# A change to a kernel

A Trainium2 kernel in raw Bass. Each change is traced through the code before it is run; then its result is given, and at the end why.

## The inputs

From the reference program:

~~~python
D_MODEL = 2048
BATCH = 1
SEQ = 1024
DEPTH = 1
DEC_BATCH = 8
DEC_SEQ = 1
PAST_LEN = 256
PAGE_SIZE = 128
SSM_WIDTH = D_MODEL // 2
SSM_GROUP_SIZE = 16
SSM_GROUPS = SSM_WIDTH // SSM_GROUP_SIZE
SSM_STATE = 64
DT_MIN = 1e-3
DT_MAX = 1e-1
SB_HEAD_DIM = 128
SB_WIDTH = D_MODEL // 2
SB_HEADS = SB_WIDTH // SB_HEAD_DIM
SB_SCALE = 1.0 / math.sqrt(SB_HEAD_DIM)
SB_BIAS_LO = -7.0
SB_BIAS_HI = -5.0
Q_BLOCK = 128
RMS_EPS = 1e-6
SPLITS = (SSM_WIDTH, 2 * SSM_WIDTH, 2 * SSM_WIDTH + SB_WIDTH, 2 * SSM_WIDTH + 2 * SB_WIDTH,
          2 * SSM_WIDTH + 3 * SB_WIDTH, 2 * SSM_WIDTH + 4 * SB_WIDTH,
          2 * SSM_WIDTH + 4 * SB_WIDTH + D_MODEL)
N_IN = 2 * SSM_WIDTH + 4 * SB_WIDTH + 2 * D_MODEL
kernel_name = 'hybrid_s5_stickbreaking_gated_step'
~~~

The reference program's inputs, by name, type and shape:

~~~text
x_prompt: float32 [1, 1024, 2048]
x_sample: float32 [8, 1, 2048]
cache_k: float32 [1, 20, 128, 8, 128]
cache_v: float32 [1, 20, 128, 8, 128]
state_ssm_re: float32 [1, 8, 64, 64]
state_ssm_im: float32 [1, 8, 64, 64]
page_table: int32 [8, 2]
norm_g: float32 [1, 2048]
w_in: float32 [1, 2048, 10240]
ssm_A_re: float32 [1, 64, 64]
ssm_A_im: float32 [1, 64, 64]
ssm_log_dt: float32 [1, 64]
ssm_B_re: float32 [1, 64, 64, 16]
ssm_B_im: float32 [1, 64, 64, 16]
ssm_C_re: float32 [1, 64, 16, 64]
ssm_C_im: float32 [1, 64, 16, 64]
ssm_D: float32 [1, 1024]
glu_w: float32 [1, 1024, 1024]
glu_b: float32 [1, 1024]
sb_bias: float32 [1, 8]
w_branch_a: float32 [1, 1024, 2048]
w_branch_b: float32 [1, 1024, 2048]
w_out: float32 [1, 2048, 2048]
norm_f: float32 [2048]
~~~

## The kernel

This version passes the check below. Parts that the changes do not touch are left out, as marked.

~~~python
import math
import numpy as np
import concourse.bass as bass
from concourse import mybir
F32 = mybir.dt.float32
F32R = mybir.dt.float32r
I32 = mybir.dt.int32
ALU = mybir.AluOpType
ACT = mybir.ActivationFunctionType
AX = mybir.AxisListType
P = 128
D_MODEL, SEQ, NEW = 2048, 1024, 8
TOK = SEQ + NEW
WIDTH = D_MODEL // 2
HEADS, HEAD = 8, 128
GROUPS, GC, STATE = 64, 16, 64
N_PAGES, PAGE = 2, 128
KT = D_MODEL // P
CK = 8
FT = WIDTH // P
NB = 3
NC = TOK // NB
CH = 8
NCH = SEQ // CH
HG = 4
EPS = 1e-6
SCALE = 1.0 / math.sqrt(HEAD)
NEG = -1e30
WORK = 10400
POOL_HALF = 133
DVE_A = 24
PRIMED = 1
TILES = 10
CHUNKS = 2 * TILES
PTS = 8 * TILES
U, ZA, GB0, Q, K, V, ZB, GB1, GA0, GA1 = range(TILES)
def weight_column(tile, i):
    at = {U: 0, ZA: 1, Q: 2, K: 3, V: 4, ZB: 5}
    if tile in at:
        return at[tile] * WIDTH + i * P
    base = 6 * WIDTH + (D_MODEL if tile in (GB0, GB1) else 0)
    return base + i * 2 * P + (P if tile in (GA1, GB1) else 0)
class Carve:
    def __init__(self, buf):
        self.buf, self.at = buf, 0
    def take(self, cols, parts=P):
        a = self.buf[0:parts, self.at:self.at + cols]
        self.at += cols
        assert self.at <= WORK, self.at
        return a
class Chain:
    def __init__(self, eng, sem, base=0):
        self.eng, self.sem, self.base, self.n = eng, sem, base, 0
    def __call__(self, *instructions):
        for ins in instructions:
            self.n += 1
            ins.then_inc(self.sem, 1)
        self.eng.wait_ge(self.sem, self.base + self.n)
def build(stack, nc, x_prompt, x_sample, cache_k, cache_v, st_re, st_im, page_table, norm_g, w_in, A_re, A_im, log_dt,
          B_re, B_im, C_re, C_im, Dw, glu_w, glu_b, sb_bias, w_a, w_b, w_out, norm_f,
          y_prompt, y_sample, k_prompt, v_prompt, k_sample, v_sample, re_prompt, im_prompt, re_sample, im_sample):
    def sb(name, shape, dt=F32):
        return nc.alloc_sbuf_tensor(name, shape, dt)
    def sem(name):
        return nc.alloc_semaphore(name)
    def dram(name, shape):
        return nc.dram_tensor(name, shape, F32, kind="Internal").ap()
    XH, XL = sb("x_high", [P, KT, TOK], F32R), sb("x_low", [P, KT, TOK], F32R)
# ... lines 69 to 73 left out
    ident = sb("ident", [P, P])
    negid = sb("neg_ident", [64, 64])
    cmask = sb("causal_mask", [P, P])
    tab = sb("s5_tables", [P, 7, GROUPS])
    dcol, bias_all, glub = sb("d_col", [P, FT]), sb("sb_bias_all", [P, HEADS]), sb("glu_b", [P, FT])
# ... lines 79 to 86 left out
    acc = [nc.alloc_psum_tensor(f"acc{s}", [P, NB, 512], F32) for s in range(2)]
    side = nc.alloc_psum_tensor("side", [P, 2, 512], F32)
    side_flat = side[:, :, :].rearrange("p a b -> p (a b)")
# ... lines 90 to 116 left out
    PT = [v_flat[:, 256 * n:256 * n + 256] for n in range(4)]
    CR = c.take(P, 64)
    SR = c.take(HG * P, NEW).rearrange("p (g s) -> p g s", g=HG)
    SO = SR
# ... lines 121 to 126 left out
    ysT = c.take(P, NEW)
    fs = c.take(2 * P, HG)
    fo = c.take(P, HG)
    pw = c.take(12 * HG)
    c = Carve(work)
    qT, kT, vT = c.take(TOK), c.take(TOK), c.take(TOK)
    wT = vT[:, 0:SEQ]
    vtok = c.take(SEQ)
    zb = [c.take(SEQ) for _ in range(2)]
    ktok = zb[1]
    lk, rl = c.take(SEQ), c.take(SEQ)
    szb = c.take(TOK)
    smp = c.take(3 * P, NEW)
    c = Carve(work)
    sz = [c.take(TOK) for _ in range(2)]
    ysum = c.take(TOK)
    kv_flat = c.take(2 * N_PAGES * WIDTH)
    kv = [kv_flat[:, b * 2 * WIDTH:(b + 1) * 2 * WIDTH] for b in range(2)]
    qbc = [c.take(WIDTH) for _ in range(2)]
# ... lines 146 to 149 left out
    yin = [kv_flat[:, n * TOK:(n + 1) * TOK] for n in range(2)]
    ozin = [kv_flat[:, n * SEQ:(n + 1) * SEQ] for n in range(4)]
    c = Carve(work)
    ga, gb = [c.take(TOK) for _ in range(2)], [c.take(TOK) for _ in range(2)]
    MI = 6
# ... lines 155 to 180 left out
    at_in, v_tr, vtok_ready, k_tr, ktok_ready, new_tr, new_ready, kv_sent = [sem(s) for s in
        ("attn_in", "v_tr", "vtok_ready", "k_tr", "ktok_ready", "new_tr", "new_ready", "kv_sent")]
    sc_mm, z_ready, lr_ready, l_ready, arg_ready, w_ready, w_tr, wt_ready, pv_mm, oz_ready, oz_sent, szb_ready = [sem(s) for s in
        ("score_mm", "z_ready", "lr_ready", "log_ready", "arg_ready", "w_ready", "w_tr", "wt_ready", "pv_mm", "oz_ready",
         "oz_sent", "szb_ready")]
# ... lines 186 to 205 left out
    def f32(ap):
        return ap.bitcast(F32)
    def acc_v(s, n=NC, banks=NB):
        return acc[s][:, 0:banks, 0:n]
    def tok3(ap):
        return ap.rearrange("p (b n) -> p b n", b=NB)
    @block.sync
    def _(sp):
        for s in (oz_sent, kv_sent, at_in, st_sent, stage_sent[0], stage_sent[1]):
            sp.sem_inc(s, PRIMED)
        def load_chunk(src, k0, col, m, b):
            sp.dma_start(rawf[b], src[k0 * P:(k0 + CK) * P, col].rearrange("(k p) n -> p k n", p=P)).then_inc(raw_loaded[b], 16)
        sp.dma_start(gb_bc, norm_g[0:1, :].to_broadcast([P, D_MODEL])).then_inc(consts_in, 16)
        for b in range(2):
# ... lines 220 to 224 left out
        sp.dma_start(glub[:, :], glu_b[0].rearrange("(f p) -> p f", p=P), allow_slow_non_contiguous=True).then_inc(consts_in, 16)
        sp.dma_start(bias_all[:, :], sb_bias[0:1, :].to_broadcast([P, HEADS])).then_inc(consts_in, 16)
        for b in range(NEW):
            sp.dma_start(bias64[b * HEADS:(b + 1) * HEADS, :], sb_bias.rearrange("a h -> h a")).then_inc(consts_in, 16)
# ... lines 229 to 239 left out
        def phase_a(i, last):
            if not last:
# ... lines 242 to 247 left out
                sp.lower_val((i + 1) * 128 * 4)
            def ahead(cn):
                sp.wait_ge(lo_ready, i * CHUNKS + cn + 1)
                b = cn % 2
                if cn + 2 < CHUNKS:
                    t = (cn + 2) // 2
                    load_chunk(w_in[0], b * CK, bass.ds(weight_column(t, i), P), 0, b)
                elif not last:
                    load_chunk(w_in[0], b * CK, bass.ds(weight_column(U, i + 1), P), 0, b)
                else:
                    load_chunk(glu_w[0], 0, slice(b * P, (b + 1) * P), 0, b)
            def send(t):
                n = (ZA, GB0, Q, K, V, GB1, GA0, GA1).index(t)
                s, m = n % 2, n // 2
                sp.wait_ge(stage_ready[s], i * 4 + m + 1 + PRIMED)
                if t == Q:
                    sp.wait_ge(at_in, i * 48 + PRIMED)
                dst = {ZA: lambda: t_sza[bass.ds(i, 1)], Q: lambda: t_qkv[0:1], K: lambda: t_qkv[1:2],
                       V: lambda: t_qkv[2:3], GB0: lambda: t_sgb[bass.ds(2 * i, 1)],
                       GB1: lambda: t_sgb[bass.ds(2 * i + 1, 1)], GA0: lambda: t_sga[bass.ds(2 * i, 1)],
                       GA1: lambda: t_sga[bass.ds(2 * i + 1, 1)]}[t]()
                sp.dma_start(dst.rearrange("a p n -> (a p) n"), stage[s][:, :]).then_inc(stage_sent[s], 16)
            def s5_params(hf):
                if hf == 0:
                    sp.wait_ge(oz_sent, i * 16 + PRIMED)
                    sp.wait_ge(kv_sent, i * 80 + PRIMED)
                else:
                    sp.wait_ge(ha_ready, i * 2 + 1)
                    sp.wait_ge(seeded, i * 2 + 1)
                    sp.wait_ge(st_sent, i * 128 + 64 + PRIMED)
                g0 = i * (2 * HG) + hf * HG
                Bv = [x[0, bass.ds(g0, HG)].rearrange("g n c -> n g c") for x in (B_re, B_im)]
                Cv = [x[0, bass.ds(g0, HG)].rearrange("g c n -> (g c) n") for x in (C_re, C_im)]
                Sv = [x[0, :, bass.ds(g0, HG), :] for x in (st_re, st_im)]
                sp.dma_start(BcX[0:64], Bv[0]).then_inc(s5_in, 16)
                sp.dma_start(BcX[64:128], Bv[1]).then_inc(s5_in, 16)
                sp.dma_start(BmX[0:64], Bv[1]).then_inc(s5_in, 16)
                sp.dma_start(BmX[64:128], Bv[0]).then_inc(s5_in, 16)
                sp.dma_start(CR[:, 0:64], Cv[0]).then_inc(s5_in, 16)
                sp.dma_start(CR[:, 64:128], Cv[1]).then_inc(s5_in, 16)
                sp.dma_start(SR[:, :, 0:64], Sv[0]).then_inc(s5_in, 16)
                sp.dma_start(SR[:, :, 64:128], Sv[1]).then_inc(s5_in, 16)
            def toeplitz(hf):
                sp.wait_ge(kt_ready, i * 2 + hf + 1)
                sp.wait_ge(kt_pad, i * 2 + hf + 1)
                for tau in range(CH):
                    sp.dma_start(Toep[tau * GC:(tau + 1) * GC], Kt[:, :, tau * GC:(tau + CH) * GC]).then_inc(toep_in, 16)
            def s5_states(hf):
                g0 = i * (2 * HG) + hf * HG
                sp.wait_ge(fin_ready, i * 2 + hf + 1)
                for part, out in ((0, re_prompt), (1, im_prompt)):
                    sp.dma_start(out[0, 0, bass.ds(g0, HG), :], fo[:, part * 64:(part + 1) * 64]).then_inc(st_sent, 16)
                sp.wait_ge(ys_ready, i * 2 + hf + 1)
                for part, out in ((0, re_sample), (1, im_sample)):
                    sp.dma_start(out[0, :, bass.ds(g0, HG), :], SO[:, :, part * 64:(part + 1) * 64]).then_inc(st_sent, 16)
            def s5_out():
                sp.wait_ge(yt_ready, 2 * i + 2)
                sp.dma_start(t_y[bass.ds(i, 1)].rearrange("a p n -> (a p) n"), xy).then_inc(y_sent, 16)
            def attn_load():
                sp.wait_ge(y_sent, (i + 1) * 16)
                sp.wait_ge(st_sent, (i + 1) * 128 + PRIMED)
                sp.wait_ge(stage_sent[0], i * 64 + 48 + PRIMED)
                sp.wait_ge(stage_sent[1], i * 64 + 32 + PRIMED)
                for n, dst in enumerate((qT, kT, vT)):
                    sp.dma_start(dst, t_qkv[n]).then_inc(at_in, 16)
            def kv_out():
                for ready, src, out in ((vtok_ready, vtok, v_prompt), (ktok_ready, ktok, k_prompt)):
                    sp.wait_ge(ready, i + 1)
                    sp.dma_start(out[0, 0].rearrange("(b p) h d -> p b h d", p=P)[:, :, bass.ds(i, 1), :].rearrange("p b h d -> p b (h d)"),
                                 src.rearrange("p (b d) -> p b d", b=8)).then_inc(kv_sent, 16)
                sp.wait_ge(new_ready, i + 1)
                sp.dma_start(t_qs[:, bass.ds(i * P, P)], smp[:, 0:P]).then_inc(kv_sent, 16)
                for n, out in ((1, k_sample), (2, v_sample)):
                    sp.dma_start(out[0, :, 0, bass.ds(i, 1), :].rearrange("b h d -> b (h d)"), smp[:, n * P:(n + 1) * P]).then_inc(kv_sent, 16)
            def oz_out():
                sp.wait_ge(oz_ready, i * 8 + 8 + PRIMED)
                sp.dma_start(t_oz[bass.ds(i, 1)].rearrange("a p n -> (a p) n"), szb[:, 0:SEQ]).then_inc(oz_sent, 16)
            for cn in range(CHUNKS):
                ahead(cn)
                if cn % 2 == 1 and cn > 1 and cn // 2 - 1 not in (U, ZB):
                    send(cn // 2 - 1)
                if cn == 0:
                    s5_params(0)
                if cn == 4:
                    toeplitz(0)
                if cn == 6:
                    s5_states(0)
                    s5_params(1)
                if cn == 9:
                    toeplitz(1)
                if cn == 11:
                    s5_states(1)
                    s5_out()
                if cn == 13:
                    attn_load()
                if cn == 15:
                    kv_out()
            oz_out()
            send(GA1)
        with sp.Fori(0, FT - 1) as i:
            phase_a(i, False)
        phase_a(FT - 1, True)
        sp.wait_ge(oz_sent, FT * 16 + PRIMED)
        sp.wait_ge(kv_sent, FT * 80 + PRIMED)
        sp.wait_ge(y_sent, FT * 16)
        for s in range(2):
# ... lines 354 to 365 left out
        def load_pages(cache, b, sems):
            for n in range(N_PAGES):
                page = sp.value_load(pages[0:1, b * N_PAGES + n:b * N_PAGES + n + 1], min_val=0,
                                     max_val=cache.shape[1] - 1)
                sp.dma_start(kv[b % 2][:, n * WIDTH:(n + 1) * WIDTH],
                             cache[0, bass.ds(page, 1)].rearrange("a t h d -> (a t) (h d)")).then_inc(sems[b % 2], 16)
# ... lines 372 to 432 left out
        def out_weights(base, j, wrap):
            for b2 in range(2):
                for b in range(2):
                    sp.wait_ge(lo_ready, base + 4 * j + 2 * b2 + b + 1)
                    if wrap is None or b2 == 0:
                        load_chunk(w_out[0], b * CK, bass.ds((2 * j + b2 + 1) * P, P), 0, b)
                    elif wrap:
                        load_chunk(w_out[0], b * CK, slice(0, P), 0, b)
        for half in range(2):
# ... lines 442 to 449 left out
                sp.wait_ge(h_norm, 4 * half + blk + 1)
                sp.dma_start(y_prompt[0, (4 * half + blk) * P:(4 * half + blk + 1) * P, :], h[:, blk, :]).then_inc(y_out, 16)
        sp.wait_ge(y_out, 8 * 16)
        sp.dma_start(h[0:NEW, 0, :], x_sample.rearrange("b o n -> (b o) n")).then_inc(x_res, 16)
        sp.wait_ge(h_norm, 9)
        sp.dma_start(y_sample.rearrange("b o n -> (b o) n"), h[0:NEW, 0, :]).then_inc(y_out, 16)
        sp.wait_ge(y_out, 9 * 16)
        sp.wait_ge(kv_sent, FT * 80 + PRIMED)
        sp.wait_ge(st_sent, FT * 128 + PRIMED)
    SEED, BT, KM, PQ, YM, YS = (3, 22), (8, 30), (13, 32), (15, 34), (18, 37), (19, 38)
    XJ, UG, US, YT = 10, 11, 12, 40
    VT, KTR, NTR, SC0 = 52, 53, 54, 55
    SC = tuple(SC0 if q == 0 else 56 + 3 * (q - 1) for q in range(8))
    WT = tuple(57 + 3 * q for q in range(8))
    PV = tuple(58 + 3 * q if q < 7 else 79 for q in range(8))
    STAGED = (ZA, GB0, Q, K, V, GB1, GA0, GA1)
    def stage_of(t):
        n = STAGED.index(t)
        return n % 2, n // 2
    @block.scalar
    def _(act):
        for s in (stage_ready[0], stage_ready[1], o_ready[0], o_ready[1]):
            act.sem_inc(s, PRIMED)
        def norm_block(b, r16, done, rows, dst):
            act.wait_ge(x_in[b], r16)
            act.wait_ge(x_scaled, done + PRIMED)
            nc.scalar.activation(xsq[0:rows, :], xin[b][0:rows, :], ACT.Square, accum_out=stat[0:rows, 0:1]).then_inc(x_sq, 1)
            act.wait_ge(x_var, done + 1)
            nc.scalar.activation(stat[0:rows, 2:3], stat[0:rows, 1:2], ACT.Sqrt).then_inc(x_std, 1)
            for q in range(4):
                act.wait_ge(x_tr, done * 4 + q + 1)
                src = acc[q % 2][:, q // 2, :].rearrange("p (k t) -> p k t", k=4)[:, :, 0:rows]
                nc.scalar.copy(XH[:, 4 * q:4 * q + 4, dst], src).then_inc(x_hi, 1)
        with act.Fori(0, 4) as r:
            for b in range(2):
                norm_block(b, 16 * r + 16, 2 * r + b, P, bass.ds(r * (2 * P) + b * P, P))
        norm_block(0, 80, 8, NEW, slice(SEQ, TOK))
        act.wait_ge(raw_loaded[0], 16)
        nc.scalar.copy(hi[0][:, :, :], raw[0][:, :, :]).then_inc(hi_ready, 1)
# ... lines 489 to 507 left out
        def split_hi(b, loaded, used):
            act.wait_ge(raw_loaded[b], loaded)
            act.wait_ge(chunk_used, used + PRIMED)
            nc.scalar.copy(hi[b][:, :, :], raw[b][:, :, :]).then_inc(hi_ready, 1)
        with act.Fori(0, FT) as i:
            for p in range(PTS):
# ... lines 514 to 542 left out
                if p == XJ:
                    act.wait_ge(xj_mm, i + 1)
                    for tau in range(CH):
                        last = nc.scalar.copy(xy[:, 0:SEQ].rearrange("p (g t c) -> p t g c", g=8, t=CH)[:, tau],
                                              side_flat[:, tau * P:(tau + 1) * P].rearrange("p (g c) -> p g c", g=8))
                    last.then_inc(xj_ready, 1)
                if p == UG:
                    act.wait_ge(ug_mm, i + 1)
                    nc.scalar.copy(Ug, side_flat.rearrange("p (g j) -> p g j", g=8)).then_inc(ug_ready, 1)
                if p == US:
                    act.wait_ge(us_mm, i + 1)
                    nc.scalar.copy(Us, side[0:GC, 0, 0:64].rearrange("p (g b) -> p g b", g=8)).then_inc(us_ready, 1)
                if p == VT:
                    act.wait_ge(v_tr, i + 1)
                    nc.scalar.copy(vtok, side_flat).then_inc(vtok_ready, 1)
                if p == KTR:
                    act.wait_ge(k_tr, i + 1)
                    nc.scalar.copy(ktok, side_flat).then_inc(ktok_ready, 1)
                if p == NTR:
                    act.wait_ge(new_tr, i + 1)
                    nc.scalar.copy(smp, side[0:NEW, 0, 0:3 * P]).then_inc(new_ready, 1)
                for qb in range(8):
                    w = P * (qb + 1)
                    if p == WT[qb] - 1:
                        act.wait_ge(arg_ready, 8 * i + qb + 1 + PRIMED)
                        nc.scalar.activation(zb[qb % 2][:, 0:w], zb[qb % 2][:, 0:w], ACT.Exp).then_inc(w_ready, 1)
                    if p == WT[qb]:
                        act.wait_ge(w_tr, 8 * i + qb + 1)
                        nc.scalar.copy(wT[:, 0:w], side_flat[:, 0:w]).then_inc(wt_ready, 1)
                for qb in range(8):
                    w = P * (qb + 1)
                    if p == SC[qb]:
                        act.wait_ge(lr_ready, 8 * i + qb + 1)
                        nc.scalar.activation(lk[:, 0:w], lk[:, 0:w], ACT.Exp).then_inc(act_chain, 1)
# ... lines 577 to 607 left out
        for t in range(HEADS):
            act.wait_ge(oz_in[t % 4], 16 * (t // 4 + 1))
            nc.scalar.copy(XH[:, t, 0:SEQ], ozin[t % 4])
            if t == 0:
                act.wait_ge(ozs_ready, 1)
            nc.scalar.copy(XH[:, t, SEQ:TOK], ozs[:, t * NEW:(t + 1) * NEW]).then_inc(xa_ready, 1)
        with act.Fori(0, KT // 2) as j:
            for n in range(4):
# ... lines 616 to 633 left out
        def scale_rows(half):
            act.wait_ge(h_var, half + 1)
            nc.scalar.activation(stat[:, 2:6], hvar, ACT.Sqrt).then_inc(h_std, 1)
            act.wait_ge(h_rstd, half + 1)
            for blk in range(4):
                nc.scalar.mul(h[:, blk, :], h[:, blk, :], rstd4[:, blk:blk + 1]).then_inc(h_scaled, 1)
# ... lines 640 to 651 left out
    def _(pool):
        nc.gpsimd.memset(zero1[:, :], 0.0).then_inc(pool_chain, 1)
        nc.gpsimd.memset(ident[:, :], 0.0).then_inc(pool_chain, 1)
        nc.gpsimd.memset(negid[:, :], 0.0).then_inc(pool_chain, 1)
        nc.gpsimd.memset(cmask[:, :], 0.0).then_inc(pool_chain, 1)
        pool.wait_ge(pool_chain, 4)
        nc.gpsimd.affine_select(out=ident[:, :], in_=ident[:, :], compare_op=ALU.not_equal, fill=1.0, base=0,
# ... lines 659 to 663 left out
        PER = 2 * POOL_HALF
# ... lines 665 to 677 left out
                def wide(a, n):
                    return pwv[:, a, :].unsqueeze(2).broadcast_to([P, HG, n])
# ... lines 680 to 693 left out
                def square(cr, ci):
                    a, b = pwv[:, cr, :], pwv[:, ci, :]
                    step(nc.gpsimd.tensor_tensor(pwv[:, 7, :], a, a, ALU.mult),
                         nc.gpsimd.tensor_tensor(pwv[:, 8, :], b, b, ALU.mult),
                         nc.gpsimd.tensor_tensor(pwv[:, 9, :], a, b, ALU.mult))
                    step(nc.gpsimd.tensor_tensor(a, pwv[:, 7, :], pwv[:, 8, :], ALU.subtract),
                         nc.gpsimd.tensor_tensor(b, pwv[:, 9, :], pwv[:, 9, :], ALU.add))
# ... lines 701 to 723 left out
        for b in range(NEW):
            pool.wait_ge(pg_k[b % 2], 32 * (b // 2 + 1))
            pool.wait_ge(q_in[b % 2], 16 * (b // 2 + 1))
            kb = kv[b % 2].rearrange("p (a n) -> p a n", a=N_PAGES)
            nc.gpsimd.tensor_tensor(kb, kb, qbc[b % 2].unsqueeze(1).broadcast_to([P, N_PAGES, WIDTH]), ALU.mult).then_inc(kq_done, 1)
        pool.wait_ge(nf_in, 16)
        for n in range(8):
# ... lines 731 to 735 left out
    def _(dve):
        V = nc.vector
# ... lines 738 to 740 left out
        T = [tp[:, 64 * n:64 * n + 64] for n in range(24)]
        dve.wait_ge(par_in, 48)
        def exp_parts(x, n, r, p, s):
            step(V.tensor_scalar(n, x, 1.0 / math.log(2.0), 12582912.0, ALU.mult, ALU.add))
            step(V.tensor_scalar(n, n, -12582912.0, None, ALU.add))
            step(V.tensor_scalar(n, n, 127.0, -126.0, ALU.min, ALU.max))
            step(V.scalar_tensor_tensor(r, n, -0.693359375, x, ALU.mult, ALU.add))
            step(V.scalar_tensor_tensor(r, n, 2.12194440e-4, r, ALU.mult, ALU.add))
            step(V.tensor_scalar(p, r, 1.0 / math.factorial(9), None, ALU.mult))
            for k in range(8, 0, -1):
                step(V.scalar_tensor_tensor(p, p, 1.0 / math.factorial(k), r, ALU.add, ALU.mult))
            step(V.tensor_scalar(s.bitcast(I32), n, 127.0, 8388608.0, ALU.add, ALU.mult))
# ... lines 753 to 767 left out
        src = Y
# ... lines 769 to 808 left out
        for _ in range(3):
# ... lines 810 to 819 left out
            if _ < 2:
# ... lines 821 to 823 left out
                sc_, ss_, sr_ = T[8], T[9], T[10]
        def rsqrt(var, std, out, w, ch):
            ch(V.reciprocal(out, std))
            ch(V.tensor_tensor(w, out, out, ALU.mult))
            ch(V.tensor_tensor(w, w, var, ALU.mult))
            ch(V.tensor_scalar(w, w, -0.5, 1.5, ALU.mult, ALU.add))
            ch(V.tensor_tensor(out, out, w, ALU.mult))
        pre = step.n
        def norm_block(b, done, rows, dst, ch):
            st = stat[0:rows, :]
            dve.wait_ge(x_sq, done + 1)
            V.tensor_scalar(st[:, 1:2], st[:, 0:1], 1.0 / D_MODEL, EPS, ALU.mult, ALU.add).then_inc(x_var, 1)
            dve.wait_ge(x_std, done + 1)
            rsqrt(st[:, 1:2], st[:, 2:3], st[:, 3:4], st[:, 4:5], ch)
            V.scalar_tensor_tensor(xin[b][0:rows, :], xin[b][0:rows, :], st[:, 3:4], gb_bc[0:rows, :], ALU.mult, ALU.mult).then_inc(x_scaled, 1)
            for q in range(4):
                dve.wait_ge(x_hi, done * 4 + q + 1)
                s4 = acc[q % 2][:, q // 2, :].rearrange("p (k t) -> p k t", k=4)[:, :, 0:rows]
                V.tensor_tensor(XL[:, 4 * q:4 * q + 4, dst], s4, f32(XH[:, 4 * q:4 * q + 4, dst]), ALU.subtract).then_inc(x_lo, 1)
# ... lines 843 to 848 left out
        def split_lo(b, n1):
            dve.wait_ge(hi_ready, n1)
            V.tensor_tensor(lo[b][:, :, :], raw[b][:, :, :], f32(hi[b][:, :, :]), ALU.subtract).then_inc(lo_ready, 1)
        split_lo(0, 1)
        with dve.Fori(0, FT) as i:
            ch = Chain(dve, dve_chain, i * DVE_A + base)
            for p in range(PTS):
# ... lines 856 to 858 left out
                for hf in range(2):
# ... lines 860 to 862 left out
                    if p == PQ[hf]:
# ... lines 864 to 879 left out
                        V.tensor_tensor(V2[:, :, 1:NCH + 1], Ei, T2g, ALU.mult).then_inc(v_ready, 1)
                    if p == YM[hf]:
                        dve.wait_ge(fin_copied, 2 * i + hf + 1)
                        V.tensor_tensor(hn, hA, side[:, 1, 256:256 + HG * NEW].rearrange("p (g b) -> p g b", g=HG), ALU.add).then_inc(hn_ready, 1)
# ... lines 884 to 888 left out
                        V.tensor_tensor(fo[:, 64:128], fs[:, 64:128], fs[:, 128:192], ALU.add).then_inc(fin_ready, 1)
                if p == YT:
                    dve.wait_ge(yt_mm, 2 * i + 1)
                    for a in range(2):
                        yv, uv = [z[:, 0:SEQ].rearrange("p (j t) -> p t j", t=CH)[:, 4 * a:4 * a + 4, :] for z in (xy, uT)]
                        last = V.scalar_tensor_tensor(yv, uv, dcol[:, bass.ds(i, 1)], side[:, a, :].rearrange("p (t j) -> p t j", t=4), ALU.mult, ALU.add)
                    last.then_inc(yt_ready, 1)
                if p == YT + 1:
                    dve.wait_ge(yt_mm, 2 * i + 2)
                    V.scalar_tensor_tensor(xy[:, SEQ:TOK], uT[:, SEQ:TOK], dcol[:, bass.ds(i, 1)], side[:, 0, 0:NEW], ALU.mult, ALU.add).then_inc(yt_ready, 1)
                for qb in range(8):
                    w = P * (qb + 1)
                    if p == SC[qb]:
                        z = zb[qb % 2][:, 0:w]
                        dve.wait_ge(sc_mm, 8 * i + qb + 1)
                        if qb == 1:
                            dve.wait_ge(kv_sent, (i + 1) * 80 + PRIMED)
                        V.tensor_scalar(z, side_flat[:, 0:w], SCALE, bias_all[:, bass.ds(i, 1)], ALU.mult, ALU.add).then_inc(z_ready, 1)
                        dve.wait_ge(z_ready, 8 * i + qb + 1)
                        ch(V.tensor_tensor(z[:, w - P:w], z[:, w - P:w], cmask[:, :], ALU.add))
                for qb in range(8):
                    w = P * (qb + 1)
                    if p == WT[qb] - 1:
                        dve.wait_ge(l_ready, 8 * i + qb + 1)
                        z, rv, lv = zb[qb % 2][:, 0:w], rl[:, 0:w], lk[:, 0:w]
                        ch(V.tensor_tensor_scan(rv[:, ::-1], lv[:, ::-1], rv[:, ::-1], 0.0, ALU.add, ALU.add))
                        V.tensor_tensor(z, z, rv, ALU.subtract).then_inc(arg_ready, 1)
                for qb in range(8):
                    w = P * (qb + 1)
                    if p == SC[qb]:
                        z = zb[qb % 2][:, 0:w]
                        dve.wait_ge(arg_ready, 8 * i + qb + PRIMED)
                        V.tensor_scalar(rl[:, 0:w], z, 0.0, None, ALU.max)
                        V.scalar_tensor_tensor(lk[:, 0:w], z, -1.0, z, ALU.mult, ALU.min).then_inc(lr_ready, 1)
                    if p == PV[qb]:
                        dve.wait_ge(pv_mm, 8 * i + qb + 1)
                        qs = szb[:, qb * P:(qb + 1) * P]
                        V.tensor_tensor(qs, qs, side[:, 0, 0:P], ALU.mult).then_inc(oz_ready, 1)
            assert ch.n == DVE_A, ch.n
        base += FT * DVE_A
        ch = Chain(dve, dve_chain, base)
        for t in range(FT):
            dve.wait_ge(xa_ready, t + 1)
            V.tensor_tensor(XL[:, t, :], yin[t % 2], f32(XH[:, t, :]), ALU.subtract).then_inc(xb_ready, 1)
        for f in range(FT):
            split_lo((f + 1) % 2, GLU0 + f + 2)
            if f < 4:
# ... lines 936 to 941 left out
            dve.wait_ge(xb_ready, FT + f)
            ch(V.tensor_tensor(ysum, f32(XH[:, f, :]), f32(XL[:, f, :]), ALU.add))
            ch(V.tensor_tensor(g, g, ysum, ALU.mult))
            dve.wait_ge(sz_in[f % 2], 16 * (f // 2 + 1))
            V.tensor_tensor(g, g, sz[f % 2], ALU.mult).then_inc(y2_ready, 1)
# ... lines 947 to 959 left out
        for t in range(HEADS):
            dve.wait_ge(xa_ready, 2 * FT + t + 1)
            V.tensor_tensor(XL[:, t, 0:SEQ], ozin[t % 4], f32(XH[:, t, 0:SEQ]), ALU.subtract)
            V.tensor_tensor(XL[:, t, SEQ:TOK], ozs[:, t * NEW:(t + 1) * NEW], f32(XH[:, t, SEQ:TOK]), ALU.subtract).then_inc(xb_ready, 1)
        with dve.Fori(0, KT // 2) as j:
            for n in range(4):
# ... lines 966 to 975 left out
                    V.tensor_tensor(stage[b][:, :], ga[b], gb[b], ALU.add).then_inc(br_n, 1)
        for t in range(KT):
            dve.wait_ge(xa_ready, 3 * FT + t + 1)
            V.tensor_tensor(XL[:, t, :], m_in[t % MI], f32(XH[:, t, :]), ALU.subtract).then_inc(xb_ready, 1)
        dbase = base + ch.n
        def out_tiles(half, j, last, c2):
            for n in range(4):
                if not (last and n == 3):
                    split_lo((n + 1) % 2, j * 4 + (OUT0 + 32 * half + n + 2))
                if n % 2:
                    s = n // 2
                    dve.wait_ge(o_tr[s], j + 8 * half + 1 + PRIMED)
                    dve.wait_ge(x_res, (half + 1) * 64)
                    hs = h[:, :, bass.ds(j * (2 * P) + s * P, P)]
                    V.tensor_tensor(hs, hs, side[:, s, :].rearrange("p (b f) -> p b f", b=4), ALU.add).then_inc(o_added[s], 1)
                    dve.wait_ge(o_added[s], j + 8 * half + 1 + PRIMED)
                    sq = stage[s][:, 520:1032].rearrange("p (b f) -> p b f", b=4)
                    c2(V.tensor_tensor(sq, hs, hs, ALU.mult))
                    c2(V.tensor_reduce(ssum[:, :, bass.ds(j * 2 + s, 1)].rearrange("p b o -> p (b o)"), sq, axis=AX.X, op=ALU.add))
        def rows(half, c2):
            c2(V.tensor_reduce(hvar, ssum[:, :, :], axis=AX.X, op=ALU.add))
            V.tensor_scalar(hvar, hvar, 1.0 / D_MODEL, EPS, ALU.mult, ALU.add).then_inc(h_var, 1)
            dve.wait_ge(h_std, half + 1)
            rsqrt(hvar, stat[:, 2:6], rstd4[:, :], w4[:, :], c2)
            V.tensor_copy(w4[:, :], rstd4[:, :]).then_inc(h_rstd, 1)
# ... lines 1001 to 1025 left out
    def _(pe):
        mm, tr = nc.tensor.matmul, nc.tensor.transpose
        for s in (chunk_used, o_tr[0], o_tr[1]):
            pe.sem_inc(s, PRIMED)
        def one(out, lhsT, rhs):
            return mm(out, lhsT, rhs, start=True, stop=True)
        def x_block(b, done, rows):
            pe.wait_ge(x_scaled, done + 1 + PRIMED)
            pe.wait_ge(x_lo, 4 * done + PRIMED)
            for q in range(4):
                for k in range(4):
                    last = tr(acc[q % 2][:, q // 2, k * P:k * P + rows], xin[b][0:rows, (4 * q + k) * P:(4 * q + k + 1) * P], ident[0:rows, 0:rows])
                last.then_inc(x_tr, 1)
# ... lines 1039 to 1050 left out
        ALL = [(a, a * NC, NC) for a in range(NB)]
        def products(b, kk, kx, s, cols, first, last):
            for w, x, start, stop in ((hi, XH, first, False), (hi, XL, False, False), (lo, XH, False, last)):
                for a, c0, n in cols:
                    ins = mm(acc[s][:, a, 0:n], w[b][:, kk, :], x[:, kx, c0:c0 + n], start=start, stop=stop)
            return ins
        def split_ready(n1):
            pe.wait_ge(hi_ready, n1)
            pe.wait_ge(lo_ready, n1)
        def acc_free(i, t):
            if t in (0, 1):
                pe.wait_ge(stage_ready[t], i * 4 + PRIMED)
            elif t - 2 == U:
                pe.wait_ge(u_ready, i + 1)
            elif t - 2 == ZB:
                pe.wait_ge(szb_ready, i + 1)
            else:
                s, m = stage_of(t - 2)
                pe.wait_ge(stage_ready[s], i * 4 + m + 1 + PRIMED)
        with pe.Fori(0, FT) as i:
            for p in range(PTS):
# ... lines 1072 to 1080 left out
                for hf in range(2):
                    if p == SEED[hf]:
                        pe.wait_ge(s5_in, i * 256 + 128 * (hf + 1))
                        if hf == 0:
                            pe.wait_ge(tab_ready, 1)
                            pe.wait_ge(oz_ready, 8 * i + PRIMED)
                        else:
                            pe.wait_ge(ys_ready, 2 * i + 1)
# ... lines 1089 to 1149 left out
                if p == UG:
                    pe.wait_ge(xj_ready, i + 1)
                    for g in range(8):
                        last = tr(side_flat[:, g * P:(g + 1) * P], xy[:, g * P:(g + 1) * P], ident[:, :])
                    last.then_inc(ug_mm, 1)
                if p == US:
                    pe.wait_ge(ug_ready, i + 1)
                    for g in range(8):
                        last = one(side[0:GC, 0, g * NEW:(g + 1) * NEW], ident[:, g * GC:(g + 1) * GC], uT[:, SEQ:TOK])
                    last.then_inc(us_mm, 1)
                if p == YT:
                    pe.wait_ge(ys_ready, 2 * i + 2)
                    for tt in range(CH):
                        last = tr(side_flat[:, tt * P:(tt + 1) * P], xy[:, tt * P:(tt + 1) * P], ident[:, :])
                    last.then_inc(yt_mm, 1)
                if p == YT + 1:
                    pe.wait_ge(yt_ready, 2 * i + 1)
                    one(side[:, 0, 0:NEW], ysT, ident[0:NEW, 0:NEW]).then_inc(yt_mm, 1)
                if p == VT:
                    pe.wait_ge(at_in, i * 48 + 48 + PRIMED)
                    pe.wait_ge(yt_ready, 2 * i + 2)
                    for kb in range(8):
                        last = tr(side_flat[:, kb * P:(kb + 1) * P], vT[:, kb * P:(kb + 1) * P], ident[:, :])
                    last.then_inc(v_tr, 1)
                if p == KTR:
                    pe.wait_ge(vtok_ready, i + 1)
                    for kb in range(8):
                        last = tr(side_flat[:, kb * P:(kb + 1) * P], kT[:, kb * P:(kb + 1) * P], ident[:, :])
                    last.then_inc(k_tr, 1)
                if p == NTR:
                    pe.wait_ge(ktok_ready, i + 1)
                    for n, src in enumerate((qT, kT, vT)):
                        last = one(side[0:NEW, 0, n * P:(n + 1) * P], src[:, SEQ:TOK], ident[:, :])
                    last.then_inc(new_tr, 1)
                for qb in range(8):
                    w = P * (qb + 1)
                    if p == SC[qb]:
                        if qb == 0:
                            pe.wait_ge(new_ready, i + 1)
                        elif qb == 1:
                            pe.wait_ge(z_ready, 8 * i + 1)
                        else:
                            pe.wait_ge(oz_ready, 8 * i + qb - 1 + PRIMED)
                        for a in range(0, w, 512):
                            e = min(a + 512, w)
                            last = one(side_flat[:, a:e], qT[:, qb * P:(qb + 1) * P], kT[:, a:e])
                        last.then_inc(sc_mm, 1)
                for qb in range(8):
                    if p == WT[qb]:
                        pe.wait_ge(w_ready, 8 * i + qb + 1)
                        if qb < 7:
                            pe.wait_ge(z_ready, 8 * i + qb + 2)
                        else:
                            pe.wait_ge(oz_ready, 8 * i + 7 + PRIMED)
                        for kb in range(qb + 1):
                            last = tr(side_flat[:, kb * P:(kb + 1) * P], zb[qb % 2][:, kb * P:(kb + 1) * P], ident[:, :])
                        last.then_inc(w_tr, 1)
                    if p == PV[qb]:
                        pe.wait_ge(wt_ready, 8 * i + qb + 1)
                        for kb in range(qb + 1):
                            last = mm(side[:, 0, 0:P], vtok[:, kb * P:(kb + 1) * P], wT[:, kb * P:(kb + 1) * P], start=kb == 0, stop=kb == qb)
                        last.then_inc(pv_mm, 1)
        for f in range(FT):
            if f < 2:
                pe.wait_ge(stage_ready[f], FT * 4 + PRIMED)
            else:
                pe.wait_ge(glu_n, f - 1)
            split_ready(GLU0 + f + 1)
            for k in range(CK):
                if f == 0:
                    pe.wait_ge(xb_ready, k + 1)
                last = products(f % 2, k, k, f % 2, ALL, k == 0, k == CK - 1)
            last.then_inc(chunk_used, 1)
            if f == 3:
                pe.wait_ge(zs_part, NEW)
                pe.wait_ge(oz_ready, 8 * FT + PRIMED)
                for n in range(N_PAGES):
                    last = one(side[0:64, 0, n * P:(n + 1) * P], Zs[:, n * 64:(n + 1) * 64], ident[:, :])
                last.then_inc(zs_tr, 1)
            if f == 4:
                pe.wait_ge(sw_ready, 1)
                for n in range(N_PAGES):
                    last = one(side[:, 0, n * 64:(n + 1) * 64], s_z[:, n * P:(n + 1) * P], ident[0:64, 0:64])
                last.then_inc(sw_tr, 1)
            if f >= 5:
# ... lines 1235 to 1258 left out
        def turn(half, j, s):
            pe.wait_ge(o_ready[s], j + (8 * half + 1) + PRIMED)
            pe.wait_ge(o_added[s], j + 8 * half + PRIMED)
            for blk in range(4):
                last = tr(side[:, s, blk * P:(blk + 1) * P], stage[s][:, blk * P:(blk + 1) * P], ident[:, :])
            last.then_inc(o_tr[s], 1)
# ... lines 1265 to 1285 left out
_INS = ["x_prompt", "x_sample", "cache_k", "cache_v", "state_ssm_re", "state_ssm_im", "page_table", "norm_g", "w_in",
        "ssm_A_re", "ssm_A_im", "ssm_log_dt", "ssm_B_re", "ssm_B_im", "ssm_C_re", "ssm_C_im", "ssm_D", "glu_w", "glu_b",
        "sb_bias", "w_branch_a", "w_branch_b", "w_out", "norm_f"]
_OUTS = [(1, SEQ, D_MODEL), (NEW, 1, D_MODEL), (1, 1, SEQ, HEADS, HEAD), (1, 1, SEQ, HEADS, HEAD),
         (1, NEW, 1, HEADS, HEAD), (1, NEW, 1, HEADS, HEAD), (1, 1, GROUPS, STATE), (1, 1, GROUPS, STATE),
         (1, NEW, GROUPS, STATE), (1, NEW, GROUPS, STATE)]
def kernel(**inputs):
# ... lines 1293 to 1297 left out
    for name in _INS:
        a = np.ascontiguousarray(inputs[name])
        arrays[f"in_{name}"] = a
        args.append(nc.dram_tensor(f"in_{name}", a.shape, mybir.dt.from_np(a.dtype), kind="ExternalInput").ap())
    for n, shape in enumerate(_OUTS):
        args.append(nc.dram_tensor(f"out_{n}", shape, F32, kind="ExternalOutput").ap())
# ... lines 1304 to 1308 left out
~~~

## The check

Each version is built for the chip and then run in the instruction-level simulator with its race detector on. The run must end, and the outputs must be finite and agree with the reference within bounds. A version can fail by a data race, a semaphore race, a deadlock, NaN or inf, wrong values, a read of memory that it has not written, or a refusal by the build. The simulator fills memory that was never written with NaN and refuses most reads of bytes that still belong to an earlier tile.

## Change 1, to the kernel above

~~~diff
--- before.py
+++ after.py
@@ -26,7 +26,7 @@
 EPS = 1e-6
 SCALE = 1.0 / math.sqrt(HEAD)
 NEG = -1e30
-WORK = 10400
+WORK = 10656
 POOL_HALF = 133
 DVE_A = 24
 PRIMED = 1
@@ -133,7 +133,7 @@
     wT = vT[:, 0:SEQ]
     vtok = c.take(SEQ)
     zb = [c.take(SEQ) for _ in range(2)]
-    ktok = zb[1]
+    ktok = c.take(SEQ)
     lk, rl = c.take(SEQ), c.take(SEQ)
     szb = c.take(TOK)
     smp = c.take(3 * P, NEW)
@@ -310,11 +310,11 @@
                 sp.wait_ge(stage_sent[1], i * 64 + 32 + PRIMED)
                 for n, dst in enumerate((qT, kT, vT)):
                     sp.dma_start(dst, t_qkv[n]).then_inc(at_in, 16)
-            def kv_out():
-                for ready, src, out in ((vtok_ready, vtok, v_prompt), (ktok_ready, ktok, k_prompt)):
-                    sp.wait_ge(ready, i + 1)
-                    sp.dma_start(out[0, 0].rearrange("(b p) h d -> p b h d", p=P)[:, :, bass.ds(i, 1), :].rearrange("p b h d -> p b (h d)"),
-                                 src.rearrange("p (b d) -> p b d", b=8)).then_inc(kv_sent, 16)
+            def rows_out(ready, src, out):
+                sp.wait_ge(ready, i + 1)
+                sp.dma_start(out[0, 0].rearrange("(b p) h d -> p b h d", p=P)[:, :, bass.ds(i, 1), :].rearrange("p b h d -> p b (h d)"),
+                             src.rearrange("p (b d) -> p b d", b=8)).then_inc(kv_sent, 16)
+            def new_out():
                 sp.wait_ge(new_ready, i + 1)
                 sp.dma_start(t_qs[:, bass.ds(i * P, P)], smp[:, 0:P]).then_inc(kv_sent, 16)
                 for n, out in ((1, k_sample), (2, v_sample)):
@@ -333,15 +333,18 @@
                 if cn == 6:
                     s5_states(0)
                     s5_params(1)
-                if cn == 9:
+                if cn == 10:
                     toeplitz(1)
-                if cn == 11:
+                if cn == 12:
                     s5_states(1)
                     s5_out()
                 if cn == 13:
                     attn_load()
                 if cn == 15:
-                    kv_out()
+                    rows_out(vtok_ready, vtok, v_prompt)
+                    new_out()
+                if cn == 18:
+                    rows_out(ktok_ready, ktok, k_prompt)
             oz_out()
             send(GA1)
         with sp.Fori(0, FT - 1) as i:
@@ -456,12 +459,13 @@
         sp.wait_ge(y_out, 9 * 16)
         sp.wait_ge(kv_sent, FT * 80 + PRIMED)
         sp.wait_ge(st_sent, FT * 128 + PRIMED)
-    SEED, BT, KM, PQ, YM, YS = (3, 22), (8, 30), (13, 32), (15, 34), (18, 37), (19, 38)
-    XJ, UG, US, YT = 10, 11, 12, 40
-    VT, KTR, NTR, SC0 = 52, 53, 54, 55
-    SC = tuple(SC0 if q == 0 else 56 + 3 * (q - 1) for q in range(8))
-    WT = tuple(57 + 3 * q for q in range(8))
-    PV = tuple(58 + 3 * q if q < 7 else 79 for q in range(8))
+    SEED, BT, KM, PQ, YM, YS = (3, 25), (9, 33), (13, 35), (15, 37), (18, 40), (19, 41)
+    XJ, UG, US, YT = 10, 11, 12, 43
+    VT, NTR, KTR = 52, 53, 65
+    SC = (54, 55, 58, 61, 64, 68, 72, 75)
+    ST = SC[1:] + (78,)
+    WT = (56, 59, 62, 66, 70, 74, 77, 79)
+    PV = tuple(p + 1 for p in WT[:7]) + (79,)
     STAGED = (ZA, GB0, Q, K, V, GB1, GA0, GA1)
     def stage_of(t):
         n = STAGED.index(t)
@@ -563,7 +567,7 @@
                     nc.scalar.copy(smp, side[0:NEW, 0, 0:3 * P]).then_inc(new_ready, 1)
                 for qb in range(8):
                     w = P * (qb + 1)
-                    if p == WT[qb] - 1:
+                    if p == ST[qb]:
                         act.wait_ge(arg_ready, 8 * i + qb + 1 + PRIMED)
                         nc.scalar.activation(zb[qb % 2][:, 0:w], zb[qb % 2][:, 0:w], ACT.Exp).then_inc(w_ready, 1)
                     if p == WT[qb]:
@@ -898,21 +902,19 @@
                     V.scalar_tensor_tensor(xy[:, SEQ:TOK], uT[:, SEQ:TOK], dcol[:, bass.ds(i, 1)], side[:, 0, 0:NEW], ALU.mult, ALU.add).then_inc(yt_ready, 1)
                 for qb in range(8):
                     w = P * (qb + 1)
-                    if p == SC[qb]:
-                        z = zb[qb % 2][:, 0:w]
-                        dve.wait_ge(sc_mm, 8 * i + qb + 1)
-                        if qb == 1:
-                            dve.wait_ge(kv_sent, (i + 1) * 80 + PRIMED)
-                        V.tensor_scalar(z, side_flat[:, 0:w], SCALE, bias_all[:, bass.ds(i, 1)], ALU.mult, ALU.add).then_inc(z_ready, 1)
-                        dve.wait_ge(z_ready, 8 * i + qb + 1)
-                        ch(V.tensor_tensor(z[:, w - P:w], z[:, w - P:w], cmask[:, :], ALU.add))
-                for qb in range(8):
-                    w = P * (qb + 1)
-                    if p == WT[qb] - 1:
+                    if p == ST[qb]:
                         dve.wait_ge(l_ready, 8 * i + qb + 1)
                         z, rv, lv = zb[qb % 2][:, 0:w], rl[:, 0:w], lk[:, 0:w]
                         ch(V.tensor_tensor_scan(rv[:, ::-1], lv[:, ::-1], rv[:, ::-1], 0.0, ALU.add, ALU.add))
                         V.tensor_tensor(z, z, rv, ALU.subtract).then_inc(arg_ready, 1)
+                for qb in range(8):
+                    w = P * (qb + 1)
+                    if p == SC[qb]:
+                        z = zb[qb % 2][:, 0:w]
+                        dve.wait_ge(sc_mm, 8 * i + qb + 1)
+                        V.tensor_scalar(z, side_flat[:, 0:w], SCALE, bias_all[:, bass.ds(i, 1)], ALU.mult, ALU.add).then_inc(z_ready, 1)
+                        dve.wait_ge(z_ready, 8 * i + qb + 1)
+                        ch(V.tensor_tensor(z[:, w - P:w], z[:, w - P:w], cmask[:, :], ALU.add))
                 for qb in range(8):
                     w = P * (qb + 1)
                     if p == SC[qb]:
@@ -982,8 +984,8 @@
             for n in range(4):
                 if not (last and n == 3):
                     split_lo((n + 1) % 2, j * 4 + (OUT0 + 32 * half + n + 2))
-                if n % 2:
-                    s = n // 2
+                if n >= 2:
+                    s = n - 2
                     dve.wait_ge(o_tr[s], j + 8 * half + 1 + PRIMED)
                     dve.wait_ge(x_res, (half + 1) * 64)
                     hs = h[:, :, bass.ds(j * (2 * P) + s * P, P)]
@@ -1172,12 +1174,12 @@
                         last = tr(side_flat[:, kb * P:(kb + 1) * P], vT[:, kb * P:(kb + 1) * P], ident[:, :])
                     last.then_inc(v_tr, 1)
                 if p == KTR:
-                    pe.wait_ge(vtok_ready, i + 1)
+                    pe.wait_ge(z_ready, 8 * i + 5)
                     for kb in range(8):
                         last = tr(side_flat[:, kb * P:(kb + 1) * P], kT[:, kb * P:(kb + 1) * P], ident[:, :])
                     last.then_inc(k_tr, 1)
                 if p == NTR:
-                    pe.wait_ge(ktok_ready, i + 1)
+                    pe.wait_ge(vtok_ready, i + 1)
                     for n, src in enumerate((qT, kT, vT)):
                         last = one(side[0:NEW, 0, n * P:(n + 1) * P], src[:, SEQ:TOK], ident[:, :])
                     last.then_inc(new_tr, 1)
@@ -1197,7 +1199,9 @@
                 for qb in range(8):
                     if p == WT[qb]:
                         pe.wait_ge(w_ready, 8 * i + qb + 1)
-                        if qb < 7:
+                        if qb == 3:
+                            pe.wait_ge(ktok_ready, i + 1)
+                        elif qb < 7:
                             pe.wait_ge(z_ready, 8 * i + qb + 2)
                         else:
                             pe.wait_ge(oz_ready, 8 * i + 7 + PRIMED)
~~~

### Trace

**Step 1. The diff, in order.**
- `WORK` goes from 10400 to 10656 columns.
- `ktok` stops being `zb[1]` and takes its own `SEQ` columns. `lk`, `rl`, `szb` and `smp` move up by 1024.
- `kv_out` splits into `rows_out` and `new_out`. Each still adds 16 to `kv_sent` per DMA.
- SP: `toeplitz(1)` moves to cn 10, `s5_states(1)` and `s5_out` to cn 12, and the `ktok` store to cn 18.
- Schedule: the second-half S5 points and `YT` move by 3. `NTR` is 53 and `KTR` is 65. `SC`, `WT` and `PV` are new tables, and `ST` is a new one.
- ACT: the Exp on `zb` now runs at `ST[qb]`.
- DVE: the scan block moves to `ST[qb]` and ahead of the score block. The `kv_sent` wait at qb 1 is gone.
- DVE `out_tiles`: the additions run at n 2 and 3 with `s = n - 2`.
- PE: `KTR` waits on `z_ready`, `NTR` waits on `vtok_ready`, and `WT[3]` waits on `ktok_ready`.

**Step 2. Space.** The attention carve is 3·1032 = 3096, then `vtok` to 4120, two `zb` to 6168, `ktok` to 7192, `lk` and `rl` to 9240, `szb` to 10272, and `smp` to 10656. This equals `WORK`, so the assert in `take` holds. The growth is 256 columns, or 1 KiB per partition. The full SBUF total cannot be formed because allocations are left out.

**Step 3. Is the removed `kv_sent` wait still needed?** It kept DVE from writing `zb[1]` while the K rows were being stored from the same bytes. With `ktok` at 6168 to 7192 and `zb[1]` at 5144 to 6168, the two are disjoint. The count per trip remains one V store, three new-token stores and one K store, so 5·16 = 80. `s5_params(0)` of the next trip still waits `kv_sent` at `i * 80 + PRIMED`. The removal closes for `zb[1]`.

**Step 4. Do the moved buffers meet live S5 data?** `attn_load` waits for `y_sent` and the full `st_sent`, and PE at p 52 waits `at_in`. Buffers written from the attention transposes onward therefore follow those stores. In the other direction, `s5_params(0)` waits `oz_sent` and `kv_sent`. Columns 9632 to 10656 did not belong to attention before. Which S5 scratch lies there, and what guards its first Pool write, is left out. That question stays open and carries no verdict.

**Step 5. The tables, evaluated.**
- `SC` = 54, 55, 58, 61, 64, 68, 72, 75.
- `ST` = 55, 58, 61, 64, 68, 72, 75, 78.
- `WT` = 56, 59, 62, 66, 70, 74, 77, 79.
- `PV` = 57, 60, 63, 67, 71, 75, 78, 79.

`PV[5]` and `SC[7]` are both 75.

**Step 6. First trips, i = 0.** At p 52 PE transposes V. At 53 `NTR` waits `vtok_ready` 1, and ACT copies `vtok` at its p 52. At 54 `SC[0]` waits `new_ready` 1. At 55 `SC[1]` waits `z_ready` 1, which DVE gives at its p 54. DVE at 55 first runs the scan for qb 0 and then the score block for qb 1. ACT runs the Exp for qb 0, and PE at 56 finds `w_ready` 1 and waits `z_ready` 2. `PV[0]` at 57 leads to `oz_ready` 2. `SC[2]` at 58 waits `oz_ready` at 2 − 1 + 1 = 2, which is met by a `PV` at an earlier p.

**Step 7. A middle trip.** `SC[4]` at 64 waits `oz_ready` 4, given after `PV[2]` at 63. `KTR` at 65 waits `z_ready` 5, so DVE has read the scores before `side_flat` is overwritten. ACT copies to `ktok` at 65, and `WT[3]` at 66 waits `ktok_ready` 1. That also implies `z_ready` 5, which the replaced wait had asked for. `SC[5]` at 68 needs `PV[3]` at 67, and `SC[6]` at 72 needs `PV[4]` at 71. All of these are in order.

**Step 8. Is `SC[7]` satisfiable at p 75?** The wait is `pe.wait_ge(oz_ready, 8 * i + qb - 1 + PRIMED)` with qb 7 and i 0, so 7. Increments come only from the printed `V.tensor_tensor(qs, qs, side[:, 0, 0:P], ALU.mult).then_inc(oz_ready, 1)`, one per `PV`. The start value must be `PRIMED` = 1; the line that sets it is left out. It is consistent with the wait at `SEED[0]` for 8·0 + 1 and the final one for 8·FT + 1. After `PV[0]` to `PV[4]` the value is 6. The seventh unit needs qb 5.

In the PE body the loop with `if p == SC[qb]` stands before the loop with `if p == WT[qb]` and `if p == PV[qb]`. At p 75 PE therefore reaches the wait for 7 before it issues the qb 5 matmuls that raise `pv_mm` to 6. PE's waits are taken in its stream, so the later matmuls are never issued. The earlier table had `SC[7]` at 74 and `PV[5]` at 73, which kept the order.

**Step 9. Can DVE supply the seventh unit another way?** Its product for qb 5 first waits `dve.wait_ge(pv_mm, 8 * i + qb + 1)`, so 6, while `pv_mm` stays 5. DVE does not even get that far: at its p 75 the score block comes first and waits `sc_mm` 8, which belongs to the blocked PE matmul. The circle is closed: PE waits `oz_ready`, and DVE waits `sc_mm`. ACT's Exp for qb 6 and the SP stores raise neither semaphore.

**Step 10. Remaining places.** The new DVE order keeps `lk` and `rl` safe: the scan for qb − 1 precedes the writes for qb at the same p, and `arg_ready` is waited. The two chained steps per qb still total 16 in this section. In `out_tiles`, the PE placement of `turn` is left out, and that phase lies after the hang. SP's wait for `ktok_ready` at cn 18 depends on p 65, ahead of the block.

**Step 11. Weighing.** The open question of step 4 could at most give a race, and only from the second trip. The circle of step 8 occurs in trip i = 0 on every schedule, since it rests on program order within PE and on exact counts. The forecast is a deadlock at p 75 of the first trip, with PE waiting for `oz_ready` 7 while it stands at 6.

Verdict before the run: it deadlocks (chance of passing: 3 in 100).

### Result

The version deadlocked.

~~~text
DeadlockException: Deadlock detected!
simulate(): machine quiescent with 42 timeline(s) still parked — deadlock:
  core 0 I-1845: parked on SemWait { wait: SyncWait { sync_type: semaphore, id: 175, ant_name: Some("lr_ready"), wait_mode: sem_ge_reg, wait_value: None, wait_reg: Some("Activation_tmp_1840") }, receive_overhead_ns: 8 }
  core 0 I-2245: parked on SemWait { wait: SyncWait { sync_type: semaphore, id: 135, ant_name: Some("s5_in"), wait_mode: sem_ge_reg, wait_value: None, wait_reg: Some("Pool_tmp_2242") }, receive_overhead_ns: 8 }
  core 0 I-3609: parked on SemWait { wait: SyncWait { sync_type: semaphore, id: 173, ant_name: Some("score_mm"), wait_mode: sem_ge_reg, wait_value: None, wait_reg: Some("DVE_tmp_3606") }, receive_overhead_ns: 7 }
  core 0 I-6014: parked on SemWait { wait: SyncWait { sync_type: semaphore, id: 182, ant_name: Some("oz_ready"), wait_mode: sem_ge_reg, wait_value: None, wait_reg: Some("PE_tmp_5986") }, receive_overhead_ns: 29 }
[cut]
~~~

## Trying a fix

Step 8 found this fault: the PE line I-6014 parked on `oz_ready` is `SC[7]` ahead of `PV[5]` at p 75, and DVE's I-3609 on `score_mm` is step 9's other half. The repair must place `SC[7]` after 75 and before `WT[6]` at 77: 76.

~~~diff
--- before.py
+++ after.py
@@ -463,5 +463,5 @@
     XJ, UG, US, YT = 10, 11, 12, 43
     VT, NTR, KTR = 52, 53, 65
-    SC = (54, 55, 58, 61, 64, 68, 72, 75)
+    SC = (54, 55, 58, 61, 64, 68, 72, 76)
     ST = SC[1:] + (78,)
     WT = (56, 59, 62, 66, 70, 74, 77, 79)
~~~

With `SC[7]` at 76, `PV[5]` at 75 supplies `oz_ready` 7 first. `ST[6]` follows to 76, so Exp still precedes `WT[6]` at 77, and `z_ready` 8 comes at 76. `ST[7]` at 78 follows `SC[7]`. Counts and space do not change. What remains is the left-out code: S5 scratch under the moved buffers and the place of `turn` against the new `out_tiles` order. Both look likely to hold. Chance of passing: 88 in 100.

The patched version passed the check.

The run confirms that the order is restored; the patched version was not run on a chip. The patch cures the fault: `PV[5]` at 75 now precedes `SC[7]`. It gives up one point of lead for the qb 7 scores and the qb 6 scan. "The repair must place `SC[7]`" is too strong: `WT[5]` at 73 would put `PV[5]` at 74. At 77 PE's score block still stands ahead of `WT[6]`, so `SC[7]` could stand there too. Neither alternative was run. The forecast guessed at left-out S5 scratch and `turn`.

## Why change 1 failed

The deciding rule is program order against exact counts, from the code: a wait must not stand ahead, in its own engine's stream, of work that its count needs. Before the change a lower p for `PV[5]` kept this, whatever the order of the `if` blocks. The Trainium skill's TensorE page keeps matmuls in program order and lets only weight loads move ahead, so a chip would very likely hang too (not run).

The trace in hindsight. Steps 8 and 9 decided it, and they hold. The first trip and the semaphore values are the code's arithmetic, not printed in the message. Step 8 took the start value of `oz_ready` from waits, since the line setting it is left out. Step 1 omits that the first `BT` point goes from 8 to 9; the deadlock does not rest on it. Step 4 left open the S5 scratch against attention columns 9632 to 10656. The patched version leaves that layout as it is and passes with the race detector on, so the doubt is settled for the simulator only.

To carry over. When a schedule table of a software-pipelined loop is changed, compare each wait with the work that its count needs, also where that work reaches the count through another engine. On the waiting engine that work must stand earlier in the stream. If it now has a later slot, the wait cannot be met. If the two share a slot, the order of the `if` blocks decides.
